# A change to a kernel

A Trainium2 kernel in raw Bass. Each change is traced through the code before it is run; then its result is given, and at the end why.

## The inputs

From the reference program:

~~~python
D_MODEL = 1024
BATCH = 1
SEQ = 512
DEPTH = 2
CTX_LEN = 256
GRID_W = 64
MIX_WIDTH = D_MODEL
RET_HEADS = 4
RET_WIDTH = MIX_WIDTH // 4
RET_DV = RET_WIDTH // RET_HEADS
RET_DK = RET_DV // 2
GLA_HEADS = 4
GLA_WIDTH = MIX_WIDTH // 4
GLA_DV = GLA_WIDTH // GLA_HEADS
GLA_DK = GLA_DV // 2
GLA_RANK = 16
GLA_TAU = 16.0
GQA_WIDTH = MIX_WIDTH - RET_WIDTH - GLA_WIDTH
GQA_HEAD_DIM = 64
GQA_HEADS = GQA_WIDTH // GQA_HEAD_DIM
GQA_KV_HEADS = 2
GQA_GROUP = GQA_HEADS // GQA_KV_HEADS
D_FF = 4 * D_MODEL
SCAN_CHUNK = 64
Q_BLOCK = 128
ROPE_BASE = 10000.0
NORM_EPS = 1e-6
IN_SPLIT_SIZES = (RET_HEADS * RET_DK, RET_HEADS * RET_DK, RET_WIDTH, RET_WIDTH,
                  GLA_HEADS * GLA_DK, GLA_HEADS * GLA_DK, GLA_WIDTH, GLA_WIDTH, 2 * GLA_RANK,
                  GQA_WIDTH, GQA_KV_HEADS * GQA_HEAD_DIM, GQA_KV_HEADS * GQA_HEAD_DIM)
IN_WIDTH = sum(IN_SPLIT_SIZES)
kernel_name = 'hybrid_ret_gla_gqa_prefix_dit_block'
_drawn_inputs = setup_inputs
def setup_inputs(seed: int = 0) -> dict:
    key = jax.random.key(seed)
    ks = jax.random.split(key, 20)
    nrm = lambda k, shape, s: jax.random.normal(k, shape, jnp.float32) * s
    ret_logit0 = jnp.asarray(np.log(2.0 ** (5.0 + np.arange(RET_HEADS)) - 1.0), dtype=jnp.float32)
    return {
        'x': nrm(ks[0], (BATCH, SEQ, D_MODEL), 1.0),
        'c': nrm(ks[1], (BATCH, D_MODEL), 1.0),
        'ctx': nrm(ks[2], (BATCH, CTX_LEN, D_MODEL), 1.0),
        'c_ctx': nrm(ks[3], (D_MODEL,), 1.0),
        'mod_w': nrm(ks[4], (DEPTH, D_MODEL, 6 * D_MODEL), 0.5 * D_MODEL ** -0.5),
        'mod_b': nrm(ks[5], (DEPTH, 6 * D_MODEL), 0.01),
        'attn_norm_g': 1.0 + nrm(ks[6], (DEPTH, D_MODEL), 0.05),
        'mlp_norm_g': 1.0 + nrm(ks[7], (DEPTH, D_MODEL), 0.05),
        'w_in': nrm(ks[8], (DEPTH, D_MODEL, IN_WIDTH), D_MODEL ** -0.5),
        'w_out': nrm(ks[9], (DEPTH, MIX_WIDTH, D_MODEL), MIX_WIDTH ** -0.5),
        'ret_decay_logit': ret_logit0 + nrm(ks[10], (DEPTH, 2, RET_HEADS), 0.01),
        'gla_gate_w': nrm(ks[11], (DEPTH, 2, GLA_RANK, GLA_HEADS * GLA_DK), GLA_RANK ** -0.5),
        'gla_gate_b': nrm(ks[12], (DEPTH, 2, GLA_HEADS * GLA_DK), 0.1),
        'qk_norm_g': 1.0 + nrm(ks[13], (DEPTH, 2, GQA_HEAD_DIM), 0.05),
        'mlp_w1': nrm(ks[14], (DEPTH, D_MODEL, D_FF), D_MODEL ** -0.5),
        'mlp_w2': nrm(ks[15], (DEPTH, D_FF, D_MODEL), D_FF ** -0.5),
        'final_norm_g': 1.0 + nrm(ks[16], (D_MODEL,), 0.05),
    }
def setup_inputs(seed=0):
    import zlib
    import numpy as np
    out = dict(_drawn_inputs(seed))
    spreads = {}
    factors = {'attn_norm_g': 2.922, 'gla_gate_b': 8.0, 'qk_norm_g': 8.0}
    for name, (base, spread) in spreads.items():
        noise = np.random.default_rng([zlib.crc32(name.encode()), seed]).standard_normal(out[name].shape)
        drawn = base * np.exp(spread * noise) if base else spread * noise
        out[name] = __import__('jax').numpy.asarray(drawn.astype(out[name].dtype))
    for name, factor in factors.items():
        out[name] = (out[name] * factor).astype(out[name].dtype)
    return out
~~~

## The kernel

This version passes the check below. Parts that the changes do not touch are left out, as marked.

~~~python
from contextlib import ExitStack
import concourse.bass as bass
from concourse import mybir
F32 = mybir.dt.float32
F32R = mybir.dt.float32r
ALU = mybir.AluOpType
ACT = mybir.ActivationFunctionType
AX = mybir.AxisListType
P = 128
D = 1024
KT = D // P
CTX, LAT = 256, 512
T = CTX + LAT
TT = T // P
DEPTH = 2
CH = 64
NCH = T // CH
FF = 4 * D
NFG = FF // D
EPS = 1e-6
RING = 4
SLAB = 256
DK, DV = 32, 64
HD = 64
HQ = 8
QB = 256
KSCALE = DK ** -0.5
TAU = 16.0
W_IN = 2336
W_IN_SLABS = [(256, 256), (0, 256), (512, 256), (1024, 256), (1536, 32), (768, 256), (1280, 256),
              (2080, 256), (1568, 256), (1824, 256)]
(RET_V, RET_QK, RET_G, GLA_V, GLA_LOW, GLA_QK, GLA_G, ATT_KV, ATT_Q01, ATT_Q23) = range(10)
N_MOD = 6 * D // P
SH_A, SC_A, GT_A, SH_M, SC_M, GT_M = (KT * i for i in range(6))
COLS_C = 0
COLS_FG = 16
COLS_L = 24
L_MODB, L_AG, L_MG, L_QG, L_KG, L_GB, L_RD, L_N = 0, 48, 56, 64, 65, 66, 68, 70
def layer_program():
    win = [("w", "in", s) for s in range(len(W_IN_SLABS))]
    phases = {}
    phases["start"] = [("p" if n in (0, 2, 4) else "m", 0, n) for n in range(8)]
    rest = [("m", 0, n) for n in range(8, 24)]
    mixed = []
    for s, slab in enumerate(win):
        take = units_of(slab) if s else 1
        mixed += (rest[:1] if s else []) + [slab] + rest[s > 0:take]
        rest = rest[take:]
    assert not rest
    phases["in0"] = mixed
    w = [("w", "out", s) for s in range(4)]
    phases["out0"] = [w[0], ("m", 1, 0), w[1], ("m", 1, 1), ("m", 1, 2), w[2], ("m", 1, 3), w[3]]
    phases["mlp0"] = []
    for matrix in "12":
        w1 = [("w", matrix, s) for s in range(4)]
        m1 = [("m", 1, 4 + 2 * (matrix == "2") + s) for s in range(2)]
        phases["mlp0"] += [w1[0], m1[0], w1[1], w1[2], m1[1], w1[3]]
    phases["in1"] = win[:2]
    for s in range(2, 6):
        phases["in1"] += [win[s], ("m", 1, 18 + s)]
    phases["in1"] += win[6:]
    phases["out1"] = w
    phases["mlp1"] = [("w", "1", s) for s in range(4)] + [("w", "2", s) for s in range(4)]
    return phases
def units_of(item):
    return 1 if item[1:] == ("in", GLA_LOW) else 2
def work_items(slabs):
    out, seen, summed, values = [], [], [], []
    made = 0
    for j, item in enumerate(slabs):
        if item[0] == "p":
            out += [("s", j + 1), ("p", j), ("m", j + 1)]
        elif item[0] == "m":
            if not (j and slabs[j - 1][0] == "p") and ("s", j) not in out:
                seen.append(j)
        else:
            for half in range(units_of(item)):
                out.append(("u", j, half))
                if values:
                    out.append(("t", values.pop()))
                if item[1] == "in" and (item[2] in (RET_V, GLA_V) or (item[2], half) == (ATT_KV, 1)):
                    values.append(made)
                    made += 1
                out += [("m", summed.pop())] if summed else []
                if half == 1 and not seen and slabs[j + 1:] and slabs[j + 1][0] == "m":
                    seen.append(j + 1)
                if seen:
                    summed.append(seen.pop(0))
                    out.append(("s", summed[0]))
    for j in seen:
        out += [("m", k) for k in summed] + [("s", j)]
        summed = [j]
    return out + [("m", k) for k in summed]
def build(nc, d):
    phases = layer_program()
    order = ["start", "in0", "out0", "mlp0", "in1", "out1", "mlp1"]
    repeats = {p: NFG if p.startswith("mlp") else 1 for p in order}
    first_slab, first_w, first_m = {}, {}, {}
    ns = nw = nm = 0
    is_mod = lambda s: s[0] != "w"
    for p in order:
        first_slab[p], first_w[p], first_m[p] = ns, nw, nm
        ns += repeats[p] * len(phases[p])
        nw += repeats[p] * sum(s[0] == "w" for s in phases[p])
        nm += repeats[p] * sum(is_mod(s) for s in phases[p])
    flat = [s[0] for p in order for _ in range(repeats[p]) for s in phases[p]]
    ctx = ExitStack()
    with ctx:
        def sb(name, shape, dt=F32, stack=ctx):
            return stack.enter_context(nc.sbuf_tensor(name, shape, dt))
        sems = {}
        def sem(name):
            if name not in sems:
                sems[name] = ctx.enter_context(nc.semaphore(name))
            return sems[name]
        xT = sb("xT", [P, KT, T])
        raw = sb("raw", [P, RING, KT, SLAB])
# ... lines 118 to 179 left out
        psum = ctx.enter_context(nc.psum_tensor("psum", [P, 8 * 512], F32))
# ... lines 181 to 183 left out
        w_hi_ready, w_lo_ready = sem("w_hi_ready"), sem("w_lo_ready")
        unit_done, unit_evacuated = sem("unit_done"), sem("unit_evacuated")
        mod_done, mod_evacuated = sem("mod_done"), sem("mod_evacuated")
        mod_acc_ready, mod_acc_step = sem("mod_acc_ready"), sem("mod_acc_step")
# ... lines 188 to 191 left out
        def dve_link(ins):
            steps["dve"] += 1
            ins.then_inc(dve_step, 1)
            nc.vector.wait_ge(dve_step, steps["dve"])
        def act_link(ins):
            steps["act"] += 1
            ins.then_inc(act_step, 1)
            nc.scalar.wait_ge(act_step, steps["act"])
        def phase_w(phase):
            return sum(s[0] == "w" for s in phases[phase])
        def at(phase, j, i):
            n = first_slab[phase] + j
            per = len(phases[phase])
            kinds = [s[0] for s in phases[phase]]
            assert repeats[phase] == 1 or per % RING == 0
            per_w = kinds.count("w")
            w = first_w[phase] + kinds[:j].count("w") + i * per_w
            m = first_m[phase] + j - kinds[:j].count("w") + i * (per - per_w)
            return n % RING, 16 * (n // RING + 1) + 16 * (per // RING) * i, 2 * w, m
        units_before_norm = {1: 2 * first_w["mlp0"], 2: 2 * first_w["in1"], 3: 2 * first_w["mlp1"],
                             4: 2 * (first_w["mlp1"] + 8 * NFG)}
        def cuts(t_from):
            return ((t_from, 512 - t_from), (512, T - 512))
        def spans(layer, item, half):
            if layer == 1 and not (item[1] == "in" and (item[2], half) in CTX_UNITS):
                return [(CTX, LAT, 0)]
            return [(0, 512, 0), (512, 256, 512)]
        CTX_UNITS = {(RET_V, 0), (RET_V, 1), (RET_QK, 1), (GLA_V, 0), (GLA_V, 1), (GLA_QK, 1), (GLA_LOW, 0), (ATT_KV, 0),
# ... lines 220 to 223 left out
        OUT_BANK, MAX_BANK = 6 * 512, 7 * 512
        def score_place(n):
            return psum[:, 3 * 512 * (n % 2):3 * 512 * (n % 2 + 1)]
        def attention_items(layer):
            return [(h, b, CTX // P if b == 0 else TT) for h in range(HQ) for b in range(layer, T // QB)]
        def before(layer, name):
            per_layer = {"qsq_ready": 5, "qsum_ready": 5, "qrs_ready": 5, "qrs_used": 5, "q_ready": 4, "qq_hi_ready": 4,
                         "qq_lo_ready": 4, "k_ready": 1, "kk_hi_ready": 1, "kk_lo_ready": 1, "v_ones_ready": 1}
            return layer * per_layer.get(name, len(attention_items(0)))
        def ahead(kind, phase, j, i):
            return flat[:first_slab[phase] + j].count(kind) + i * [s[0] for s in phases[phase]].count(kind)
        def joint_units(phase, i):
            return phase.startswith("in") or phase.startswith("mlp") and isinstance(i, int) and i == 0
        def behind_norm(split, n):
            phase = ("in0", "mlp0", "in1", "mlp1", None)[n]
            if phase is not None:
                for half in ((0, 1) if n == 0 else (1,)):
                    split(phase, first_weights(phase), 0, half)
        def first_weights(phase):
            return [s[0] for s in phases[phase]].index("w")
        def split_next(split, phase, n, i):
            if joint_units(phase, i):
                second = [m for m, o in enumerate(work[phase]) if o[0] == "u"][1]
                if n == second:
                    return
                n = max(n, second)
            later = [o for o in work[phase][n + 1:] if o[0] == "u"]
            if later:
                split(phase, later[0][1], i, later[0][2])
            elif repeats[phase] > 1 and not (isinstance(i, int) and i == repeats[phase] - 1):
                split(phase, first_weights(phase), i + 1, 0)
            elif order.index(phase) + 1 < len(order):
                following = order[order.index(phase) + 1]
                split(following, first_weights(following), 0, 0)
        def place_states(copy, h, dr):
            rows = slice(32 * h, 32 * h + 32)
            return copy(s_diag[rows, dr, :, DV * (h % 2):DV * (h % 2) + DV], state[rows, dr])
        def value_unit(layer, n):
            p = f"in{layer}"
            j = phases[p].index(("w", "in", (RET_V, RET_V, GLA_V, GLA_V, ATT_KV)[n]))
            return at(p, j, 0)[2] + (0, 1, 0, 1, 1)[n]
        def mod_number(phase, j):
            return j - [s[0] for s in phases[phase]][:j].count("w")
        block = ctx.enter_context(nc.Block())
        @block.sync
        def _(sp):
            sp.dma_start(cols[:], d["cols"]).then_inc(cols_ready, 16)
            sp.dma_start(squares[:], d["squares"]).then_inc(cols_ready, 16)
            def load(phase, j, i):
                item = phases[phase][j]
                slot, _, _, _ = at(phase, j, i)
                n = first_slab[phase] + j
                if n >= RING:
                    used = lambda kind, r: flat[:n + r * len(phases[phase]) - RING + 1].count(kind)
                    if isinstance(i, int):
                        before, step = {kind: used(kind, i) for kind in "wmp"}, {kind: 0 for kind in "wmp"}
                    else:
                        step = {kind: used(kind, 2) - used(kind, 1) for kind in "wmp"}
                        before = {kind: used(kind, 1) - step[kind] for kind in "wmp"}
                    waits = [(sm, each * before[kind] - less + each * step[kind] * i)
                             for sm, each, less, kind in ((mod_done, 2, 1, "p"), (mod_acc_ready, 1, 0, "m"),
                                                          (w_lo_ready, 2, 0, "w")) if before[kind]]
                layer = int(phase[-1]) if phase != "start" else 0
                dst = raw[:, slot].rearrange("p k c -> p (k c)")
                if item[0] != "w":
                    src = d["mod_w"][item[1], item[2] + (4 * i if phase == "mlp0" else 0)]
                elif item[1] == "in":
                    c0, wd = W_IN_SLABS[item[2]]
                    dst, src = dst[:, 0:KT * wd], d["w_in"][layer, :, KT * c0:KT * (c0 + wd)]
                elif item[1] == "out":
                    src = d["w_out"][layer, item[2]]
                else:
                    src = d["w_" + item[1]][layer * NFG + i, item[2]]
                if not isinstance(i, int):
                    for _, value in waits:
                        if not isinstance(value, int):
                            sp.compute_val(value)
                    sp.compute_val(src.offset * 4)
                if n >= RING:
                    for sm, value in waits:
                        sp.wait_ge(sm, value)
                sp.dma_start(dst, src).then_inc(raw_ready[slot], 16)
            for p in order:
                if repeats[p] > 1:
                    for j in range(len(phases[p])):
                        load(p, j, 0)
                    with sp.Fori(1, repeats[p]) as i:
                        for j in range(len(phases[p])):
                            load(p, j, i)
                else:
                    for j in range(len(phases[p])):
                        load(p, j, 0)
                        if p == "start" and j == 3:
                            sp.dma_start(xT[:], d["xT"]).then_inc(x_ready, 16)
                            sp.dma_start(gate_w[:], d["gate_w"]).then_inc(consts_ready, 16)
                            sp.dma_start(rope[:], d["rope"]).then_inc(consts_ready, 16)
            for k in range(KT):
                sp.wait_ge(sem("out_ready"), k + 1)
                sp.dma_start(d["out"][:, k, :], nout[:, k % 2, :]).then_inc(sem(f"out_stored{k % 2}"), 16)
            sp.wait_ge(sem("out_stored0"), 16 * KT // 2)
            sp.wait_ge(sem("out_stored1"), 16 * KT // 2)
        @block.tensor
        def _(pe):
            mm = nc.tensor.matmul
            def mod_slab(phase, j, i):
                slot, ready, _, m = at(phase, j, i)
                kind = phases[phase][j][0]
                if phase == "start" and j == 0:
                    pe.wait_ge(sem("silu_c_ready"), 1)
                if kind == "p":
                    pe.wait_ge(raw_ready[slot], ready)
                if phase != "start" or j >= 2:
                    pe.wait_ge(mod_evacuated, m - 1)
                par = (first_m[phase] + mod_number(phase, j)) % 2
                if kind == "m":
                    pe.wait_ge(mod_acc_ready, ahead("m", phase, j, i) + 1)
                    acc = mod_acc[:, ahead("m", phase, j, 0) % 2]
                    for t in range(2):
                        for s in range(2):
                            last = mm(pair[3][:, 512 * par + 2 * t + s:512 * par + 2 * t + s + 1],
                                      acc[:, s, t * P:(t + 1) * P], ones[:, 0:1], start=True, stop=True)
                    last.then_inc(mod_done, 1)
                    return
                for t in range(2):
                    o = pair[3][:, 512 * par + 2 * t:512 * par + 2 * t + 2]
                    for k in range(KT):
                        last = mm(o, raw[:, slot, k, t * P:(t + 1) * P], silu_c[:, k, :], start=(k == 0), stop=(k == KT - 1))
                last.then_inc(mod_done, 1)
            def unit(phase, j, i, halves, first):
                item = phases[phase][j]
                layer = int(phase[-1])
                _, _, u, _ = at(phase, j, i)
                u = u + halves[0]
                pe.wait_ge(w_lo_ready, u + len(halves))
                if not (phase == "in0" and item[2] == 0):
                    pe.wait_ge(unit_evacuated, u - 2 + len(halves))
                a_hi, a_lo = (u_hi, u_lo) if item[1] == "2" else (h_hi, h_lo)
                m = 32 if units_of(item) == 1 else P
                for k in range(KT):
# ... lines 363 to 367 left out
                    for half in halves:
# ... lines 369 to 372 left out
                        if k == KT - 1:
                            last.then_inc(unit_done, 2 if units_of(item) == 1 else 1)
            h_count = {"in0": 0, "out0": 1, "mlp0": 2, "in1": 3, "out1": 4, "mlp1": 5}
            def turn_values(layer, n):
                u_made = value_unit(layer, n)
                pe.wait_ge(unit_evacuated, u_made + 1)
                if n or layer:
                    pe.wait_ge(sem("values_copied"), 5 * layer + n)
                for t in range(TT):
                    last = nc.tensor.transpose(pair[2][:, t * P:(t + 1) * P], y[:, value_place[n], t * P:(t + 1) * P], ident)
                last.then_inc(sem("values_turned"), 1)
            def products(phase, i=0):
                joint = joint_units(phase, i)
                for kind, j, *half in work[phase]:
                    if kind == "t":
                        turn_values(int(phase[-1]), j)
                    elif kind == "u":
                        first = phases[phase][j][2] == 0
                        if first and joint:
                            if half[0] == 0:
                                unit(phase, j, i, (0, 1), True)
                        else:
                            unit(phase, j, i, half, first and half[0] == 0)
                    elif kind != "s":
                        mod_slab(phase, j, i)
            def norm_sum(n):
                pe.wait_ge(sem("norm_sq_used"), KT * (n + 1))
                for t0, width in cuts(CTX if n >= 3 else 0):
                    last = mm(pair[2][:, t0:t0 + width], ones, nacc[:, t0:t0 + width], start=True, stop=True)
                last.then_inc(sem("norm_sum_ready"), 1)
            def scans(layer, ty):
                S = lambda name: sem(f"{name}_{layer}_{ty}")
# ... lines 405 to 431 left out
                def scores(r):
                    t, hp = rounds[r]
                    if r >= 2:
                        pe.wait_ge(S("probs_ready"), r - 1)
                    for h in (2 * hp, 2 * hp + 1):
                        rows = slice(32 * h, 32 * h + 32)
                        for dr in range(2):
                            c0 = 512 * (h % 2) + P * dr
                            last = mm(pair[hp][:, c0:c0 + P], k_dec[rows, dr, t * P:(t + 1) * P],
                                      q_dec[rows, dr, t * P:(t + 1) * P], start=True, stop=True, skip_group_check=True)
                    last.then_inc(S("scores_ready"), 1)
# ... lines 443 to 477 left out
            def attention(layer):
                S = lambda name: sem(name)
                for n in range(5):
                    pe.wait_ge(S("qsq_ready"), before(layer, "qsq_ready") + n + 1)
                    if n >= 2:
                        pe.wait_ge(S("qrs_ready"), before(layer, "qrs_ready") + n - 1)
                    for t0, width in cuts(CTX * layer if n else 0):
                        last = mm(pair[n % 2][:, t0:t0 + width], blocks, qsq[:, n % 2, t0:t0 + width], start=True, stop=True)
                    last.then_inc(S("qsum_ready"), 1)
                pe.wait_ge(S("qrs_ready"), before(layer, "qrs_ready") + 5)
                pe.wait_ge(sem("ones_r_ready"), 1)
                items = attention_items(layer)
                def scores(n):
                    h, b, tiles = items[n]
                    if n == 0:
                        pe.wait_ge(S("kk_lo_ready"), before(layer, "kk_lo_ready") + 1)
                    pe.wait_ge(S("qq_lo_ready"), before(layer, "qq_lo_ready") + h // 2 + 1)
                    if n >= 2:
                        pe.wait_ge(S("exp_ready"), before(layer, "exp_ready") + n - 1)
                    for k in range(tiles):
                        for m, kk in enumerate((kk_hi, kk_lo)):
                            last = mm(score_place(n)[:, k * QB:(k + 1) * QB], kk[:, h // 4, k * P:(k + 1) * P],
                                      qq[:, h // 2 % 2, h % 2, b * QB:(b + 1) * QB], start=(k % 2 == 0 and m == 0),
                                      stop=False, skip_group_check=True)
                    last.then_inc(S("att_scores_ready"), 1)
                def turn_max(n):
                    pe.wait_ge(S("mx_ready"), before(layer, "mx_ready") + n + 1)
                    if n >= 1:
                        pe.wait_ge(S("neg_diag_ready"), before(layer, "neg_diag_ready") + n)
                    for i in range(2):
                        last = nc.tensor.transpose(psum[:, MAX_BANK + P * i:MAX_BANK + P * (i + 1)],
                                                   mx[:, n % 2, P * i:P * (i + 1)], ident)
                    last.then_inc(S("mx_turned"), 1)
                def subtract_max(n):
                    pe.wait_ge(S("neg_diag_ready"), before(layer, "neg_diag_ready") + n + 1)
                    for k in range(items[n][2]):
                        last = mm(score_place(n)[:, k * QB:(k + 1) * QB], ones_r[:], neg_diag[:, n % 2, :], start=False,
                                  stop=True, skip_group_check=True)
                    last.then_inc(S("shifted"), 1)
# ... lines 517 to 542 left out
                    if n < len(items):
                        subtract_max(n)
            pe.wait_ge(cols_ready, 32)
            products("start")
            pe.wait_ge(consts_ready, 32)
            norm_sum(0)
            for layer in range(DEPTH):
                products(f"in{layer}")
                pe.wait_ge(unit_evacuated, 2 * first_w[f"in{layer}"] + 20)
                pe.wait_ge(mod_evacuated, first_m[f"out{layer}"])
                scans(layer, 0)
                scans(layer, 1)
                attention(layer)
                products(f"out{layer}")
                norm_sum(2 * layer + 1)
                products(f"mlp{layer}", 0)
                with pe.Fori(1, NFG - 1) as i:
                    products(f"mlp{layer}", i)
                products(f"mlp{layer}", NFG - 1)
                norm_sum(2 * layer + 2)
        @block.scalar
        def _(act):
            F = nc.scalar.activation
            def split_hi(phase, j, i, half):
                item = phases[phase][j]
                slot, ready, u, _ = at(phase, j, i)
                u = u + half
                act.wait_ge(raw_ready[slot], ready)
                if not (phase == "in0" and item[2] == 0):
                    act.wait_ge(unit_done, u - 1)
                if units_of(item) == 1:
                    src = raw[:, slot].rearrange("p k c -> p (k c)")[:, 0:KT * 32].rearrange("p (k c) -> p k c", k=KT)
                    F(w_hi[:, 0, :, 0:32], src, ACT.Copy).then_inc(w_hi_ready, 2)
                else:
                    F(w_hi[:, half], raw[:, slot, :, half * P:(half + 1) * P], ACT.Copy).then_inc(w_hi_ready, 1)
# ... lines 578 to 625 left out
            def scans(layer, ty):
                S = lambda name: sem(f"{name}_{layer}_{ty}")
                t_from = 0 if layer == 0 else CTX
                if ty == 1:
                    for dr in range(2):
                        act.wait_ge(S("negabs_ready"), dr + 1)
                        act_link(F(bcum[:, dr], bcum[:, dr], ACT.Exp))
                        F(bcum[:, dr], bcum[:, dr], ACT.Ln, bias=1.0).then_inc(S("softplus_ready"), 1)
                s = 1.0 if ty == 0 else 1.0 / TAU
                for dr in range(2):
                    act.wait_ge(S("bcum_ready"), dr + 1)
                    F(q_dec[:, dr], bcum[:, dr], ACT.Exp, scale=s).then_inc(S("decays_ready"), 1)
                    F(k_dec[:, dr], bcum[:, dr], ACT.Exp, scale=-s).then_inc(S("decays_ready"), 1)
                act.wait_ge(S("k2T_in_psum"), 2)
                F(k2T[:, 1].rearrange("p t c -> p (t c)"), pair[1][:, 0:T], ACT.Copy).then_inc(S("k2T_ready1"), 1)
                act.wait_ge(sem("s_diag_clear"), layer + 1)
                for dr in range(2):
                    act.wait_ge(S("state_ready"), dr + 1)
                    for h in range(3):
                        place_states(lambda o, i: F(o, i, ACT.Copy), h, dr).then_inc(S("s_diag_ready_a"), 1)
                act.wait_ge(S("s_diag_ready"), 2)
                act.wait_ge(S("s_diag_ready_a"), 6)
                for hp in range(2):
                    F(state[:, hp].rearrange("p c e -> p (c e)")[:, t_from:], y[:, 2 * ty + hp, t_from:], ACT.Exp,
                      scale=-1.0).then_inc(S("gate_exp_ready"), 1)
                act.wait_ge(S("o_ready"), 1)
                for hp in range(2):
                    if ty == 0:
                        F(g2[:, hp, t_from:], pair[2 + hp][:, t_from:T], ACT.Copy).then_inc(S("stat_in_ready"), 1)
                    else:
                        F(bcum[:, hp, t_from:], pair[2 + hp][:, t_from:T], ACT.Square).then_inc(S("stat_in_ready"), 1)
                if ty == 0:
                    for hp in range(2):
                        act.wait_ge(S("centred_ready"), hp + 1)
                        F(bcum[:, hp, t_from:], g2[:, hp, t_from:], ACT.Square).then_inc(S("stat_in_ready"), 1)
                base = 2 if ty == 0 else 0
                for hp in range(2):
                    act.wait_ge(S("stat_ready"), base + hp + 1)
                    act_link(F(q_dec[:, hp, t_from:], pair[hp][:, t_from:T], ACT.Ln, bias=EPS))
                    F(q_dec[:, hp, t_from:], q_dec[:, hp, t_from:], ACT.Exp, scale=-0.5).then_inc(S("head_rs_ready"), 1)
            def attention(layer):
                S = lambda name: sem(name)
                act.wait_ge(sem(f"y_done_{layer}_1"), 1)
                for n in range(5):
                    src = y[:, 3 + n, CTX * layer:] if n else att_k[:]
                    if n >= 2:
                        act.wait_ge(S("qsum_ready"), before(layer, "qsum_ready") + n - 1)
                    F(qsq[:, n % 2, CTX * layer if n else 0:], src, ACT.Square).then_inc(S("qsq_ready"), 1)
                    if n >= 1:
                        root(S, layer, n - 1, CTX * layer if n > 1 else 0)
                    if n == 1:
                        F(v_ones[:, :, :, 0:HD], att_v.rearrange("p t (g e) -> p t g e", g=2), ACT.Copy).then_inc(
                            S("v_ones_ready"), 1)
                root(S, layer, 4, CTX * layer)
                act.wait_ge(S("k_ready"), before(layer, "k_ready") + 1)
                for kv in range(2):
                    for half in range(2):
                        last = F(kk_hi[64 * half:64 * half + 64, kv], att_k[64 * kv:64 * kv + 64], ACT.Copy)
                last.then_inc(S("kk_hi_ready"), 1)
                items = attention_items(layer)
                per = len(items) // 4
                def split_q(p):
                    act.wait_ge(S("q_ready"), before(layer, "q_ready") + p + 1)
                    if p >= 2:
                        act.wait_ge(S("att_scores_ready"), before(layer, "att_scores_ready") + per * (p - 1))
                    for half in range(2):
                        rows = slice(64 * half, 64 * half + 64)
                        last = F(qq[rows, p % 2, half, CTX * layer:], y[rows, 4 + p, CTX * layer:], ACT.Copy)
                    last.then_inc(S("qq_hi_ready"), 1)
                split_q(0)
                act.wait_ge(S("qrs_used"), before(layer, "qrs_used") + 5)
                for n in range(len(items) + 2):
                    if n >= 2:
                        act.wait_ge(S("att_out_ready"), before(layer, "att_out_ready") + n - 1)
                        if n >= 4:
                            act.wait_ge(S("y_att_ready"), before(layer, "y_att_ready") + n - 3)
                        F(rsum[:, n % 2], psum[HD:P, OUT_BANK:OUT_BANK + QB], ACT.Ln).then_inc(S("sums_read"), 1)
                    if n < len(items):
                        act.wait_ge(S("shifted"), before(layer, "shifted") + n + 1)
                        width = QB * items[n][2]
                        F(pexp[:, n % 2, 0:width], score_place(n)[:, 0:width], ACT.Exp, scale=HD ** -0.5).then_inc(
                            S("exp_ready"), 1)
                    if n >= 2:
                        act.wait_ge(S("sums_read"), before(layer, "sums_read") + n - 1)
                        F(rsum[:, n % 2], rsum[:, n % 2], ACT.Exp, scale=-1.0).then_inc(S("rsum_ready"), 1)
                    if n % per == 1 and n // per + 1 < HQ // 2:
                        split_q(n // per + 1)
            def root(S, layer, n, t_from):
                act.wait_ge(S("qsum_ready"), before(layer, "qsum_ready") + n + 1)
                if n >= 2:
                    act.wait_ge(S("qrs_used"), before(layer, "qrs_used") + n - 1)
                act_link(F(qrs[:, n % 2, t_from:], pair[n % 2][:, t_from:T], ACT.Ln, bias=EPS))
                F(qrs[:, n % 2, t_from:], qrs[:, n % 2, t_from:], ACT.Exp, scale=-0.5).then_inc(S("qrs_ready"), 1)
            def split_y(layer):
                t_from = 0 if layer == 0 else CTX
                act.wait_ge(sem("y_att_ready"), before(layer, "y_att_ready") + len(attention_items(layer)))
                for k in range(KT):
                    F(h_hi[:, k, t_from:], y[:, k, t_from:], ACT.Copy).then_inc(h_hi_ready, 1)
            nc.scalar.preload_act_table_set("natural_log_exp_and_others")
            act.wait_ge(cols_ready, 32)
            F(ones_r[:], ones, ACT.Copy).then_inc(sem("ones_r_ready"), 1)
            act.wait_ge(sem("ln_first"), 1)
            act_link(F(lgam[:, :, :], small[:, 0:4].rearrange("p (l d) -> p l d", l=2), ACT.Exp))
            F(lgam[:, :, :], lgam[:, :, :], ACT.Ln, bias=1.0).then_inc(sem("lgam_softplus"), 1)
            F(silu_c[:], cols[:, 0:16].rearrange("p (k s) -> p k s", s=2), ACT.Exp, scale=-1.0).then_inc(sem("exp_c_ready"), 1)
# ... lines 731 to 745 left out
        def _(dve):
            V = nc.vector
            shuffles = {w: [(p // (2 * w)) * 2 * w + (p % (2 * w) + w) % (2 * w) for p in range(32)] for w in (8, 16)}
            def split_lo(phase, j, i, half):
                item = phases[phase][j]
                slot, ready, u, _ = at(phase, j, i)
                u = u + half
                dve.wait_ge(raw_ready[slot], ready)
                if units_of(item) == 1:
                    dve.wait_ge(w_hi_ready, u + 2)
                    src = raw[:, slot].rearrange("p k c -> p (k c)")[:, 0:KT * 32].rearrange("p (k c) -> p k c", k=KT)
                    V.tensor_tensor(w_lo[:, 0, :, 0:32], src, w_hi[:, 0, :, 0:32].bitcast(F32),
                                    ALU.subtract).then_inc(w_lo_ready, 2)
                else:
                    dve.wait_ge(w_hi_ready, u + 1)
                    V.tensor_tensor(w_lo[:, half], raw[:, slot, :, half * P:(half + 1) * P], w_hi[:, half].bitcast(F32),
                                    ALU.subtract).then_inc(w_lo_ready, 1)
            def in_target(s, half):
                if s == ATT_KV:
                    return att_k[:] if half == 0 else y[:, value_place[4]]
                if s in (RET_QK, GLA_QK):
                    return {RET_QK: (ret_q, ret_k), GLA_QK: (gla_q, gla_k)}[s][half][:]
                return y[:, {RET_V: 4, GLA_V: 6, RET_G: 0, GLA_G: 2, ATT_Q01: 4, ATT_Q23: 6}[s] + half]
            def evacuate(phase, j, i, half):
# ... lines 770 to 776 left out
                if item[1] == "in":
# ... lines 778 to 790 left out
                    if item[2] == ATT_Q01:
                        dve.wait_ge(unit_evacuated, at(phase, phases[phase].index(("w", "in", RET_QK)), 0)[2] + half + 1)
                        rotate((ret_q, ret_k)[half], 0, 8, sem("retention_rotated"), nsq[:, 0, 0:LAT], nsq[:, 1, 0:LAT])
                        dve.wait_ge(sem("retention_rotated"), 2 * layer + half + 1)
# ... lines 795 to 814 left out
            def sum_mod(phase, j, i):
                slot, ready, _, m = at(phase, j, i)
                n = ahead("m", phase, j, i)
                if repeats[phase] > 1:
                    dve.wait_ge(mod_done, m - 1)
                else:
                    mods = [k for k in flat if k != "w"]
                    earlier = [x for x in range(m) if mods[x] == "m"]
                    if len(earlier) >= 2:
                        dve.wait_ge(mod_done, earlier[-2] + 1)
                    elif not earlier:
                        dve.wait_ge(sem("silu_c_ready"), 1)
                dve.wait_ge(raw_ready[slot], ready)
                for k in range(KT):
                    for s in range(2):
# ... lines 830 to 836 left out
                        if k < KT - 1:
                            ins.then_inc(mod_acc_step, 1)
                ins.then_inc(mod_acc_ready, 1)
            def evacuate_mod(phase, j, i):
                item = phases[phase][j]
                _, _, _, m = at(phase, j, i)
                par = (first_m[phase] + mod_number(phase, j)) % 2
                dve.wait_ge(mod_done, m + 1)
                l = item[1]
                ps = pair[3][:, 512 * par:512 * par + 4].rearrange("p (t s) -> p t s", s=2)
                base = COLS_L + L_N * l + L_MODB
                n = item[2] + (4 * i if phase == "mlp0" else 0)
                if phase == "mlp0":
                    out = modv[:, l].rearrange("p (n t) s -> p n (t s)", t=2)[:, bass.ds(n, 1), :].rearrange("p n (t s) -> p (n t) s", s=2)
                    bias = cols[:, base:base + N_MOD].rearrange("p (n t) -> p n t", t=2)[:, bass.ds(n, 1), :]
                    bias = bias.rearrange("p n (t s) -> p (n t) s", s=1)
                else:
                    out = modv[:, l, 2 * n:2 * n + 2, :]
                    bias = cols[:, base + 2 * n:base + 2 * n + 2].rearrange("p (t s) -> p t s", s=1)
                V.tensor_tensor(out, ps, bias.to_broadcast([P, 2, 2]), ALU.add).then_inc(mod_evacuated, 1)
            def run(phase, i=0):
                todo = None
# ... lines 859 to 881 left out
            def sum_squares(n, lat_only):
                rows = slice(CTX if lat_only else 0, T)
                for k in range(1, KT):
                    dve.wait_ge(sem("norm_sq_ready"), KT * n + k + 1)
                    a = nsq[:, 0, rows] if k == 1 else nacc[:, rows]
                    ins = V.tensor_tensor(nacc[:, rows], a, nsq[:, k % 2, rows], ALU.add)
                    ins.then_inc(sem("norm_sq_used"), 2 if k == 1 else 1)
                    dve.wait_ge(sem("norm_sq_used"), KT * n + k + 1)
            def norm(n, lat_only, final=False):
# ... lines 891 to 894 left out
                if not final:
                    g = cols[:, COLS_L + L_N * l + (L_AG, L_MG)[n % 2]:][:, 0:KT].rearrange("p (k s) -> p k s", s=1)
                    dve.wait_ge(mod_evacuated, {0: 8, 1: 24, 2: 44, 3: 48}[n])
                    dve_link(V.scalar_tensor_tensor(out=gain[:], in0=modv[:, l, sc:sc + KT, :], scalar=1.0,
                                                    in1=g.to_broadcast([P, KT, 2]), op0=ALU.add, op1=ALU.mult))
# ... lines 900 to 920 left out
            def low_part(n, k, segs):
                l, sh = n // 2, (SH_A, SH_M)[n % 2]
                dve.wait_ge(h_hi_ready, h_base[n] + k + 1)
                for t0, t1, s in segs:
                    last = V.scalar_tensor_tensor(out=h_lo[:, k, t0:t1], in0=nsq[:, k % 2, t0:t1],
                                                  scalar=modv[:, l, sh + k, s:s + 1], in1=h_hi[:, k, t0:t1].bitcast(F32),
                                                  op0=ALU.add, op1=ALU.subtract)
                last.then_inc(h_lo_ready, 1)
            h_base = {0: 0, 1: 16, 2: 24, 3: 40}
            def rotate(x, table, width, done, sw, tt):
                lat = x[:, CTX:T]
                dve_link(V.stream_shuffle(sw, lat, shuffles[width]))
                dve_link(V.tensor_tensor(tt, lat, rope[:, table, :], ALU.mult))
                dve_link(V.tensor_tensor(sw, sw, rope[:, table + 1, :], ALU.mult))
                V.tensor_tensor(lat, tt, sw, ALU.add).then_inc(done, 1)
            def scans(layer, ty):
                S = lambda name: sem(f"{name}_{layer}_{ty}")
# ... lines 938 to 1021 left out
            def attention(layer):
                S = lambda name: sem(name)
# ... lines 1024 to 1026 left out
                    dve.wait_ge(S("qrs_ready"), before(layer, "qrs_ready") + n + 1)
                    t0 = CTX * layer if n else 0
                    ins = V.scalar_tensor_tensor(out=x[:, t0:], in0=x[:, t0:], scalar=cols[:, gc:gc + 1],
                                                 in1=qrs[:, n % 2, t0:], op0=ALU.mult, op1=ALU.mult)
                    ins.then_inc(S("qrs_used"), 1)
                    dve.wait_ge(S("qrs_used"), before(layer, "qrs_used") + n + 1)
                    done = S("q_ready" if n else "k_ready")
                    rotate(x, 2, 16, done, rope_sw[:], rope_t[:])
                    dve.wait_ge(done, before(layer, "q_ready") + n if n else layer + 1)
                dve.wait_ge(S("kk_hi_ready"), before(layer, "kk_hi_ready") + 1)
                for kv in range(2):
                    src = slice(64 * kv, 64 * kv + 64)
                    for half in range(2):
                        last = V.tensor_tensor(kk_lo[64 * half:64 * half + 64, kv], att_k[src], kk_hi[src, kv].bitcast(F32),
                                               ALU.subtract)
                last.then_inc(S("kk_lo_ready"), 1)
                items = attention_items(layer)
                per = len(items) // 4
                def split_q(p):
                    dve.wait_ge(S("qq_hi_ready"), before(layer, "qq_hi_ready") + p + 1)
                    for half in range(2):
                        rows, other = slice(64 * half, 64 * half + 64), slice(64 - 64 * half, 128 - 64 * half)
                        last = V.tensor_tensor(qq[other, p % 2, half, CTX * layer:], y[rows, 4 + p, CTX * layer:],
                                               qq[rows, p % 2, half, CTX * layer:].bitcast(F32), ALU.subtract)
                    last.then_inc(S("qq_lo_ready"), 1)
                def largest(n):
                    dve.wait_ge(S("att_scores_ready"), before(layer, "att_scores_ready") + n + 1)
                    width = QB * items[n][2]
                    V.tensor_reduce(mx[:, n % 2], score_place(n)[:, 0:width].rearrange("p (k q) -> p q k", q=QB), AX.X,
                                    ALU.max).then_inc(S("mx_ready"), 1)
                def negate_max(n):
                    dve.wait_ge(S("mx_turned"), before(layer, "mx_turned") + n + 1)
                    top = small[:, 2 * (n % 2):2 * (n % 2) + 2]
                    dve_link(V.tensor_reduce(top, psum[:, MAX_BANK:MAX_BANK + 2 * P].rearrange("p (i k) -> p i k", i=2),
                                             AX.X, ALU.max))
                    if n >= 2:
                        dve.wait_ge(S("shifted"), before(layer, "shifted") + n - 1)
                    for i in range(2):
                        last = V.tensor_scalar(neg_diag[:, n % 2, P * i:P * (i + 1)], ident, top[:, i:i + 1], -1.0,
                                               ALU.mult, ALU.mult)
                    last.then_inc(S("neg_diag_ready"), 1)
                def out_place(n):
                    h, b, _ = items[n]
                    return y[64 * (h % 2):64 * (h % 2) + 64, 4 + h // 2, b * QB:(b + 1) * QB]
                def take_out(n):
                    dve.wait_ge(S("att_out_ready"), before(layer, "att_out_ready") + n + 1)
                    V.tensor_copy(out_place(n), psum[0:HD, OUT_BANK:OUT_BANK + QB]).then_inc(S("out_read"), 1)
                def divide(n):
                    dst = out_place(n)
                    dve.wait_ge(S("out_read"), before(layer, "out_read") + n + 1)
                    dve.wait_ge(S("rsum_ready"), before(layer, "rsum_ready") + n + 1)
                    V.tensor_tensor(dst, dst, rsum[:, n % 2], ALU.mult).then_inc(S("y_att_ready"), 1)
                split_q(0)
                largest(0)
                for n in range(len(items) + 3):
# ... lines 1082 to 1085 left out
                    if 2 <= n < len(items) + 2:
                        take_out(n - 2)
                    if n >= 3:
                        divide(n - 3)
                    if n % per == 1 and n // per + 1 < HQ // 2:
                        split_q(n // per + 1)
                dve.wait_ge(S("y_att_ready"), before(layer, "y_att_ready") + len(items))
            def split_y(layer):
                t_from = 0 if layer == 0 else CTX
                for k in range(KT):
                    dve.wait_ge(h_hi_ready, (8, 32)[layer] + k + 1)
                    V.tensor_tensor(h_lo[:, k, t_from:], y[:, k, t_from:], h_hi[:, k, t_from:].bitcast(F32),
                                    ALU.subtract).then_inc(h_lo_ready, 1)
            V.memset(small[:], 0.0).then_inc(sem("small_clear"), 1)
            dve.wait_ge(sem("small_clear"), 1)
            dve.wait_ge(cols_ready, 32)
            for l in range(DEPTH):
                rd = COLS_L + L_N * l + L_RD
                last = V.scalar_tensor_tensor(out=small[:, 2 * l:2 * l + 2], in0=cols[:, rd:rd + 2], scalar=-1.0,
# ... lines 1105 to 1119 left out
            for layer in range(DEPTH):
# ... lines 1121 to 1125 left out
                split_y(layer)
                dve.wait_ge(mod_evacuated, (24, 48)[layer])
                run(f"out{layer}")
                norm(2 * layer + 1, layer == 1)
# ... lines 1130 to 1150 left out
def kernel(**inputs):
# ... lines 1152 to 1157 left out
    def tiles(m):
        return np.ascontiguousarray(m.reshape(KT, P, -1).transpose(1, 0, 2))
    def slabs(w, groups):
        lead, cols = w.shape[:-2], w.shape[-1]
        w = w.reshape(lead + (groups, KT, P, cols // SLAB, SLAB))
        n = len(lead)
        w = w.transpose(tuple(range(n + 1)) + (n + 3, n + 2, n + 1, n + 4))
        return np.ascontiguousarray(w).reshape(lead + (groups, cols // SLAB, P, KT * SLAB))
# ... lines 1166 to 1172 left out
    win = a["w_in"].reshape(DEPTH, KT, P, W_IN).transpose(0, 2, 1, 3)
    arrays["w_in"] = np.concatenate([win[..., c:c + w].reshape(DEPTH, P, KT * w) for c, w in sorted(W_IN_SLABS)], axis=2)
    def col(v):
        return v.reshape(-1, P).T
    parts = [np.stack([col(a["c"][0]), col(a["c_ctx"])], axis=2).reshape(P, 2 * KT), col(a["final_norm_g"])]
    for l in range(DEPTH):
        parts += [col(a["mod_b"][l]), col(a["attn_norm_g"][l]), col(a["mlp_norm_g"][l]),
                  np.tile(a["qk_norm_g"][l, 0], 2)[:, None], np.tile(a["qk_norm_g"][l, 1], 2)[:, None],
# ... lines 1181 to 1198 left out
    same = i // CH == j // CH
# ... lines 1200 to 1202 left out
    drams = {k: nc.dram_tensor(f"in_{k}", v.shape, mybir.dt.float32, kind="ExternalInput").ap() for k, v in arrays.items()}
    drams["out"] = nc.dram_tensor("out", (P, KT, LAT), mybir.dt.float32, kind="ExternalOutput").ap()
# ... lines 1205 to 1208 left out
~~~

## The check

Each version is built for the chip and then run in the instruction-level simulator with its race detector on. The run must end, and the outputs must be finite and agree with the reference within bounds. A version can fail by a data race, a semaphore race, a deadlock, NaN or inf, wrong values, a read of memory that it has not written, or a refusal by the build. The simulator fills memory that was never written with NaN and refuses most reads of bytes that still belong to an earlier tile.

## Change 1, to the kernel above

~~~diff
--- before.py
+++ after.py
@@ -39,15 +39,16 @@
 def layer_program():
     win = [("w", "in", s) for s in range(len(W_IN_SLABS))]
     phases = {}
-    phases["start"] = [("p" if n in (0, 2, 4) else "m", 0, n) for n in range(8)]
-    rest = [("m", 0, n) for n in range(8, 24)]
+    phases["start"] = [("pm"[n % 2], 0, n) for n in range(8)]
+    rest = [("m", 0, n) for n in range(8, 20)]
     mixed = []
-    for s, slab in enumerate(win):
-        take = units_of(slab) if s else 1
-        mixed += (rest[:1] if s else []) + [slab] + rest[s > 0:take]
+    for s, take in enumerate((1, 2, 1, 1, 0, 2, 1, 2, 1, 1)):
+        ahead = 1 if s and take else 0
+        mixed += rest[:ahead] + [win[s]] + rest[ahead:take]
         rest = rest[take:]
     assert not rest
     phases["in0"] = mixed
+    phases["prep0"] = [("p", 0, 20 + n) for n in range(4)]
     w = [("w", "out", s) for s in range(4)]
     phases["out0"] = [w[0], ("m", 1, 0), w[1], ("m", 1, 1), ("m", 1, 2), w[2], ("m", 1, 3), w[3]]
     phases["mlp0"] = []
@@ -69,7 +70,7 @@
     made = 0
     for j, item in enumerate(slabs):
         if item[0] == "p":
-            out += [("s", j + 1), ("p", j), ("m", j + 1)]
+            out += [("s", j + 1), ("p", j), ("m", j + 1)] if slabs[j + 1:] and slabs[j + 1][0] == "m" else [("p", j)]
         elif item[0] == "m":
             if not (j and slabs[j - 1][0] == "p") and ("s", j) not in out:
                 seen.append(j)
@@ -93,7 +94,7 @@
     return out + [("m", k) for k in summed]
 def build(nc, d):
     phases = layer_program()
-    order = ["start", "in0", "out0", "mlp0", "in1", "out1", "mlp1"]
+    order = ["start", "in0", "prep0", "out0", "mlp0", "in1", "out1", "mlp1"]
     repeats = {p: NFG if p.startswith("mlp") else 1 for p in order}
     first_slab, first_w, first_m = {}, {}, {}
     ns = nw = nm = 0
@@ -252,7 +253,7 @@
                 split(phase, later[0][1], i, later[0][2])
             elif repeats[phase] > 1 and not (isinstance(i, int) and i == repeats[phase] - 1):
                 split(phase, first_weights(phase), i + 1, 0)
-            elif order.index(phase) + 1 < len(order):
+            elif phase != "in0" and order.index(phase) + 1 < len(order):
                 following = order[order.index(phase) + 1]
                 split(following, first_weights(following), 0, 0)
         def place_states(copy, h, dr):
@@ -280,9 +281,11 @@
                     else:
                         step = {kind: used(kind, 2) - used(kind, 1) for kind in "wmp"}
                         before = {kind: used(kind, 1) - step[kind] for kind in "wmp"}
-                    waits = [(sm, each * before[kind] - less + each * step[kind] * i)
-                             for sm, each, less, kind in ((mod_done, 2, 1, "p"), (mod_acc_ready, 1, 0, "m"),
-                                                          (w_lo_ready, 2, 0, "w")) if before[kind]]
+                    waits = [(sm, each * before[kind] + each * step[kind] * i)
+                             for sm, each, kind in ((mod_acc_ready, 1, "m"), (w_lo_ready, 2, "w")) if before[kind]]
+                    if before["p"]:
+                        last = [m for m, kind in enumerate(k for k in flat if k != "w") if kind == "p"][before["p"] - 1]
+                        waits.append((mod_done, last + 1))
                 layer = int(phase[-1]) if phase != "start" else 0
                 dst = raw[:, slot].rearrange("p k c -> p (k c)")
                 if item[0] != "w":
@@ -313,8 +316,9 @@
                 else:
                     for j in range(len(phases[p])):
                         load(p, j, 0)
-                        if p == "start" and j == 3:
+                        if p == "start" and j == 5:
                             sp.dma_start(xT[:], d["xT"]).then_inc(x_ready, 16)
+                        if p == "in0" and j == 2:
                             sp.dma_start(gate_w[:], d["gate_w"]).then_inc(consts_ready, 16)
                             sp.dma_start(rope[:], d["rope"]).then_inc(consts_ready, 16)
             for k in range(KT):
@@ -486,6 +490,9 @@
                     last.then_inc(S("qsum_ready"), 1)
                 pe.wait_ge(S("qrs_ready"), before(layer, "qrs_ready") + 5)
                 pe.wait_ge(sem("ones_r_ready"), 1)
+                if layer == 0:
+                    products("prep0")
+                    pe.wait_ge(mod_evacuated, first_m["out0"])
                 items = attention_items(layer)
                 def scores(n):
                     h, b, tiles = items[n]
@@ -549,7 +556,7 @@
             for layer in range(DEPTH):
                 products(f"in{layer}")
                 pe.wait_ge(unit_evacuated, 2 * first_w[f"in{layer}"] + 20)
-                pe.wait_ge(mod_evacuated, first_m[f"out{layer}"])
+                pe.wait_ge(mod_evacuated, first_m["prep0" if layer == 0 else "out1"])
                 scans(layer, 0)
                 scans(layer, 1)
                 attention(layer)
@@ -718,6 +725,8 @@
                 F(qrs[:, n % 2, t_from:], qrs[:, n % 2, t_from:], ACT.Exp, scale=-0.5).then_inc(S("qrs_ready"), 1)
             def split_y(layer):
                 t_from = 0 if layer == 0 else CTX
+                if layer == 0:
+                    split_hi("out0", first_weights("out0"), 0, 0)
                 act.wait_ge(sem("y_att_ready"), before(layer, "y_att_ready") + len(attention_items(layer)))
                 for k in range(KT):
                     F(h_hi[:, k, t_from:], y[:, k, t_from:], ACT.Copy).then_inc(h_hi_ready, 1)
@@ -1033,6 +1042,8 @@
                     done = S("q_ready" if n else "k_ready")
                     rotate(x, 2, 16, done, rope_sw[:], rope_t[:])
                     dve.wait_ge(done, before(layer, "q_ready") + n if n else layer + 1)
+                    if layer == 0 and n >= 2:
+                        evacuate_mod("prep0", n - 2, 0)
                 dve.wait_ge(S("kk_hi_ready"), before(layer, "kk_hi_ready") + 1)
                 for kv in range(2):
                     src = slice(64 * kv, 64 * kv + 64)
@@ -1040,6 +1051,8 @@
                         last = V.tensor_tensor(kk_lo[64 * half:64 * half + 64, kv], att_k[src], kk_hi[src, kv].bitcast(F32),
                                                ALU.subtract)
                 last.then_inc(S("kk_lo_ready"), 1)
+                if layer == 0:
+                    evacuate_mod("prep0", 3, 0)
                 items = attention_items(layer)
                 per = len(items) // 4
                 def split_q(p):
@@ -1092,6 +1105,8 @@
                 dve.wait_ge(S("y_att_ready"), before(layer, "y_att_ready") + len(items))
             def split_y(layer):
                 t_from = 0 if layer == 0 else CTX
+                if layer == 0:
+                    split_lo("out0", first_weights("out0"), 0, 0)
                 for k in range(KT):
                     dve.wait_ge(h_hi_ready, (8, 32)[layer] + k + 1)
                     V.tensor_tensor(h_lo[:, k, t_from:], y[:, k, t_from:], h_hi[:, k, t_from:].bitcast(F32),
~~~

### Trace

1. Hunks in order.
 - `layer_program`: "start" becomes p,m four times; in0 takes 12 m slabs (mod slabs 8 to 19) by a fixed tuple; a new phase prep0 holds four p slabs (20 to 23).
 - `work_items`: a p slab with no m after it yields `("p", j)` alone.
 - `order`: prep0 sits between in0 and out0.
 - `split_next`: in0 no longer splits the following phase's first unit.
 - `load`: the p wait becomes `mod_done` at the last p's mod index plus one.
 - SP: xT is issued after start j=5, and gate_w and rope after in0 j=2.
 - PE attention: `products("prep0")` plus a wait `mod_evacuated` 24, on PSUM banks 6 and 7.
 - PE main: the wait before the scans becomes first_m of prep0.
 - ACT and DVE `split_y`: out0 unit 0 is split there.
 - DVE attention: four `evacuate_mod("prep0", ...)` calls, into modv.

2. Totals. The tuple (1,2,1,1,0,2,1,2,1,1) sums to 12, so `assert not rest` holds. in0 is w0 m8 m9 w1 m10 m11 w2 m12 w3 w4 m13 w5 m14 m15 w6 m16 w7 m17 m18 w8 m19 w9, 22 slabs. 8+22+4 = 34, and formerly 8+26 = 34, so out0 still starts at slab 34 and ring slots beyond do not move. first_m: in0 8, prep0 20, out0 24, the last as before. Waits such as `{0: 8, 1: 24, 2: 44, 3: 48}` keep their meaning. The moved slabs 20 to 23 are GT_M, while norm 0 needs SH_A and SC_A, slabs 0 to 7, all still in start.

3. `work_items` by hand. start: s1 p0 m1 s3 p2 m3 s5 p4 m5 s7 p6 m7. prep0: p0 p1 p2 p3, the last by the empty `slabs[j + 1:]`. in0: u00 u01 t0 s1 u30 t1 m1 s2 u31 m2 s4 u60 m4 s5 u61 m5 s7 u80 m7 u81 t2 u90 t3 u110 s10 u111 m10 s12 u140 m12 s13 u141 m13 s15 u160 m15 u161 s17 u190 t4 m17 s18 u191 m18 s20 u210 m20 u211. Every mod runs once and in ascending order, so the counts of `mod_done` stay aligned.

4. Can a split in in0 ask for a slab that the ring cannot load? Slab j needs j-4 consumed. `split_next` at u31 asks for j=6, which needs j=2: s2 stands before it. At u61 it asks for 8, needing 4: s4 is earlier. At u81 it asks for 9, needing 5: s5. At u90 it asks for 11, needing 7: s7 follows u61. At u111 it asks for 14, needing 10: s10 follows u110. At u141: 16 needs 12. At u161: 19 needs 15. At u191: 21 needs 17. Each sum precedes. The sums' own loads (s12 needs w3 split, s20 needs w7 split) are satisfied too.

5. mod_acc reuse. `sum_mod` waits `earlier[-2] + 1`. For mod 7, earlier is [1,3,5], the wait is 4, and n=3 shares a buffer with n=1, which is mod 3. For mod 8 the wait is 6, and n=4 shares with n=2, mod 5. For mod 24 (out0), m indices end 18, 19, wait 19; n=16 shares with n=14, mod 18. The buffers are protected. mlp0 has four m per trip, so parity repeats.

6. Load waits. The p mods are 0,2,4,6,20,21,22,23. Slab 4: one p, `mod_done` 1. Slab 7: flat[:4] has two p, last 2, wait 3. Slab 10: four p, wait 7. Slab 34: flat[:31] has five p, last 20, wait 21; also m 16 and w 20. Slab 37: wait 24. For symbolic i, step["p"] is 0 and before["p"] is 8, so the value is a plain 24, skipped by the `compute_val` test. Reading of raw by PE in prep0 is therefore ordered before the overwrite; the old formula `2p-1` would have been too small for prep0, and it is gone.

7. Would SP stall with the moved DMAs? xT now follows load 5, which waits `mod_done` 1 and `mod_acc_ready` 1. Those come from s1 and p0, which need cols, silu_c and slabs 0 and 1. PE shows `products("start")` before `norm_sum(0)`, so PE does not need x first. The DVE opening after `lgam` is left out; a square sum placed ahead of start's sums there would close a cycle, yet nothing printed puts it there.
 gate_w and rope follow in0 j=2, slab 10, which waits `mod_done` 7 and `mod_acc_ready` 3. PE's `wait_ge(consts_ready, 32)` comes after `products("start")`, which issues all eight mods. Both increments are reachable without PE passing that wait. Every unit on PE lies after it, so rope, read in evacuations behind `unit_done`, is landed.

8. The split moved from in0. Previously in0's last unit split out0 unit 0; then SP would need slab 34, which waits on prep0's p0 in attention. Kept there, that would block ACT before attention; the condition `phase != "in0"` removes it. In `split_y`, ACT runs `split_hi("out0", 0, 0, 0)`: slab 34, slot 2, u = 20, `unit_done` ≥ 19. in0 yields 20 increments, the low unit giving 2, so unit 18 on w_hi[:,0] has finished. w_hi_ready becomes 21. DVE's `split_lo` waits 21 and gives w_lo_ready 21, which PE's first out0 unit needs. It stands before DVE's `run("out0")`, and ACT puts it before the long wait, so neither waits on the other circularly. in1 to out1 is untouched.

9. Does attention deadlock around prep0? DVE at n=2 blocks in `evacuate_mod("prep0", 0, 0)` on `mod_done` 21. PE reaches prep0 after `qrs_ready` 5. ACT's root(4) needs `qsum_ready` 5 and `qrs_used` 3; DVE issues the third `qrs_used` in its n=2 trip before the evacuation. PE's fifth sum needs qsq 5 and `qrs_ready` 3, from root(2), which needs `qrs_used` 1. So PE arrives.
 PE mod 20 waits `mod_evacuated` 19 (20 are already seen before the scans), mod 21 waits 20, mod 22 waits 21, mod 23 waits 22. DVE evacuates mods 20, 21, 22 at n=2, 3, 4 and 23 after kk_lo. kk_hi on ACT needs only root(4) and k_ready. PE then sees 24 and starts scores. Closed.

10. PSUM. mod 20 uses parity 0, bank 6; the scans used pair[3] there. ACT opens attention with `y_done_0_1`, and PE waits qsq_ready afterwards, so the scan readers lie behind it; the signalling line in DVE's scans is left out. Score writes use banks 0 to 5. OUT_BANK and MAX_BANK are banks 6 and 7, first used after `mod_evacuated` 24. Alternating mods are separated by `mod_evacuated, m - 1`, so PE and DVE are on different banks, as the Trainium skill asks when it warns that two engines in one bank and quadrant collide. qsum readers of pair[0] and pair[1] are done by `qrs_ready` 5.

11. Operands. p matmuls read raw and silu_c from SBUF in the form start already uses; silu_c was waited for at j=0 and still serves later sums. `par` for prep0 is 0,1,0,1 on both sides, since both use `first_m + mod_number`. modv columns 40 to 47 are written before DVE's `wait_ge(mod_evacuated, 24)`.

12. Weighing. The riskiest new access is PE's mod write into banks 6 and 7 inside attention; `pe.wait_ge(mod_evacuated, first_m["out0"])` closes its far side and the y_done chain its near side. The remaining doubt is the unseen DVE opening against the later xT load. The forecast is a pass.

Verdict before the run: it passes the check (chance of passing: 85 in 100).

### Result

The version passed the check.

## Why change 1 passed

A near version failed with a data race:

~~~text
RaceCondition: Single-core race (core 0)
WRITE(raw) without proper synchronization with prior op WRITE(raw) that updates raw_ready2 to 128, but this WRITE only waited on raw_ready2 >= 112. Both are SDMA packets (numbered per (queue, engine) ring, over the whole run, in the order their producers registered them): prior is packets on HWDGE queue of SP (qSPDynamicHW) engines 0,1,2,3,4,5,6,7,8,9,10,11,12,13,14,15 (#35 on engine 0); current is packets on HWDGE queue of SP (qSPDynamicHW) engines 0,1,2,3,4,5,6,7,8,9,10,11,12,13,14,15 (#39 on engine 0): same ring (engine 0), but no packet from #35 up to (not including) #39 carries DMB or WB, [cut]
[cut]
~~~

From that version to this one:

~~~diff
--- before.py
+++ after.py
@@ -282,7 +282,9 @@
                         step = {kind: used(kind, 2) - used(kind, 1) for kind in "wmp"}
                         before = {kind: used(kind, 1) - step[kind] for kind in "wmp"}
-                    waits = [(sm, each * before[kind] - less + each * step[kind] * i)
-                             for sm, each, less, kind in ((mod_done, 2, 1, "p"), (mod_acc_ready, 1, 0, "m"),
-                                                          (w_lo_ready, 2, 0, "w")) if before[kind]]
+                    waits = [(sm, each * before[kind] + each * step[kind] * i)
+                             for sm, each, kind in ((mod_acc_ready, 1, "m"), (w_lo_ready, 2, "w")) if before[kind]]
+                    if before["p"]:
+                        last = [m for m, kind in enumerate(k for k in flat if k != "w") if kind == "p"][before["p"] - 1]
+                        waits.append((mod_done, last + 1))
                 layer = int(phase[-1]) if phase != "start" else 0
                 dst = raw[:, slot].rearrange("p k c -> p (k c)")
~~~

The easiest break is the ring slot of the first `prep0` slab. It is slab 30 (slot 2, `raw_ready` 128); slab 34, the first of `out0`, reuses the slot. Before issuing slab 34, SP must know that PE has consumed slab 30. `flat[:31]` holds five p slabs, the last being mod 20, so `last + 1` makes SP wait for `mod_done` 21. PE gives that increment only after `pe.wait_ge(raw_ready[slot], ready)` with 128 and its matmuls.

The near version kept `2 * before - 1`. That equals last + 1 only while p slabs are mods 0, 2, 4, 6. Here it gives 9, met by mod 8 in in0. The other waits, `mod_acc_ready` 16 and `w_lo_ready` 20, finish with in0 and say nothing of slab 30. The message fits: a write of `raw` whose prior write brings `raw_ready2` to 128, with only 112 (slab 26) observed. Packets #35 and #39 fit slabs 30 and 34, likely with five other input loads ahead.

In the kernel before the change the p slabs were mods 0, 2, 4, so the old formula was exact. The deciding rule is in the message: same-ring writes still need synchronization. The Trainium skill agrees: descriptors on one ring start in order, but their writes need not finish in order, so the issuer waits on a completion semaphore.

On a chip. No chip run of this version is shown, and a pass in the simulator leaves that open.

The trace in hindsight. The forecast was right. Step 6 decided it: it recounted 21 for slab 34 and saw that the old formula "would have been too small for prep0". It spoke of PE's read; the message reports the write against the earlier write, and the same wait orders both. Step 7 left the DVE opening open and step 10 the signalling in DVE's scans; both rest on left-out lines. Step 10's banks also rest on the unprinted definition of `pair`. The pass settles these doubts for the simulator only.

To carry over. When slabs of a kind move to new positions in a load ring, recompute each slot-reuse wait from the last consumer's actual index; a closed formula such as 2p-1 holds only for the old pattern.
